# A change to a kernel

A Trainium2 kernel in Tile. Each change is traced through the code before it is run; then its result is given, and at the end why.

## The inputs

From the reference program:

~~~python
D_MODEL = 1024
BATCH = 1
SEQ = 512
DEPTH = 2
DEC_BATCH = 8
DEC_SEQ = 1
PAST_LEN = 2048
PAGE_SIZE = 128
N_A = DEPTH // 2
N_B = DEPTH - N_A
CONV_EXPAND = 2
D_CONV = CONV_EXPAND * D_MODEL
CONV_WIDTH = 3
N_HEADS = 16
HEAD_DIM = D_MODEL // N_HEADS
KV_HEADS = 4
GROUP = N_HEADS // KV_HEADS
D_ATTN = N_HEADS * HEAD_DIM
N_BRANCH = 3
CMP_STRIDE = 16
CMP_LEN = 2 * CMP_STRIDE
CMP_HIDDEN = HEAD_DIM
SEL_BLOCK = 64
SEL_TOPK = 16
WINDOW = 512
Q_BLOCK = 128
EPS = 1e-6
NEG = -1e30
FORCE = 1e9
SCALE = HEAD_DIM ** -0.5
kernel_name = 'yoco_shortconv_nsa_step'
_drawn_inputs = setup_inputs
def setup_inputs(seed: int = 0) -> dict:
    key = jax.random.key(seed)
    ks = jax.random.split(key, 20)
    n_pages = PAST_LEN // PAGE_SIZE
    n_used = DEC_BATCH * n_pages
    n_pool = n_used + max(1, n_used // 4)
    win_keep = min(WINDOW, PAST_LEN)
    def nrm(k, shape, scale):
        return jax.random.normal(k, shape, jnp.float32) * scale
    page_table = jax.random.permutation(ks[0], n_pool)[:n_used].reshape(DEC_BATCH, n_pages).astype(jnp.int32)
    return {
        'x_prompt': nrm(ks[1], (BATCH, SEQ, D_MODEL), 1.0),
        'x_sample': nrm(ks[2], (DEC_BATCH, DEC_SEQ, D_MODEL), 1.0),
        'cache_conv': nrm(ks[3], (N_A, DEC_BATCH, CONV_WIDTH - 1, D_CONV), 1.0),
        'cache_cmp_kv': nrm(ks[4], (n_pool, PAGE_SIZE, 2, KV_HEADS, HEAD_DIM), 1.0),
        'cache_sel_kv': nrm(ks[5], (n_pool, PAGE_SIZE, 2, KV_HEADS, HEAD_DIM), 1.0),
        'cache_win_kv': nrm(ks[6], (DEC_BATCH, win_keep, 2, KV_HEADS, HEAD_DIM), 1.0),
        'page_table': page_table,
        'norm_a': 1.0 + nrm(ks[7], (N_A, D_MODEL), 0.01),
        'conv_w_in': nrm(ks[8], (N_A, D_MODEL, 4 * D_CONV), D_MODEL ** -0.5),
        'conv_w': nrm(ks[9], (N_A, CONV_WIDTH, D_CONV), CONV_WIDTH ** -0.5),
        'conv_w_out': nrm(ks[10], (N_A, D_CONV, D_MODEL), D_CONV ** -0.5),
        'norm_kv': 1.0 + nrm(ks[11], (D_MODEL,), 0.01),
        'w_kv': nrm(ks[12], (D_MODEL, N_BRANCH * 2 * KV_HEADS * HEAD_DIM), D_MODEL ** -0.5),
        'cmp_pe': nrm(ks[13], (2, CMP_LEN, HEAD_DIM), 0.1),
        'cmp_w1': nrm(ks[14], (2, CMP_LEN * HEAD_DIM, CMP_HIDDEN), (CMP_LEN * HEAD_DIM) ** -0.5),
        'cmp_w2': nrm(ks[15], (2, CMP_HIDDEN, HEAD_DIM), CMP_HIDDEN ** -0.5),
        'norm_b': 1.0 + nrm(ks[16], (N_B, D_MODEL), 0.01),
        'w_qg': nrm(ks[17], (N_B, D_MODEL, 2 * D_ATTN + N_BRANCH * N_HEADS), D_MODEL ** -0.5),
        'w_o': nrm(ks[18], (N_B, D_ATTN, D_MODEL), D_ATTN ** -0.5),
        'norm_f': 1.0 + nrm(ks[19], (D_MODEL,), 0.01),
    }
def setup_inputs(seed=0):
    import zlib
    import numpy as np
    out = dict(_drawn_inputs(seed))
    spreads = {}
    factors = {'cache_cmp_kv': 2.849,
     'cache_sel_kv': 3.748,
     'norm_a': 3.998,
     'norm_kv': 28.914,
     'cmp_pe': 4.085,
     'norm_b': 8.0,
     'norm_f': 32.275}
    for name, (base, spread) in spreads.items():
        noise = np.random.default_rng([zlib.crc32(name.encode()), seed]).standard_normal(out[name].shape)
        drawn = base * np.exp(spread * noise) if base else spread * noise
        out[name] = __import__('jax').numpy.asarray(drawn.astype(out[name].dtype))
    for name, factor in factors.items():
        out[name] = (out[name] * factor).astype(out[name].dtype)
    return out
~~~

## The kernel

This version passes the check below. Parts that the changes do not touch are left out, as marked.

~~~python
from contextlib import ExitStack
import numpy as np
import concourse.bass as bass
import concourse.mybir as mybir
from concourse.masks import make_identity
F32 = mybir.dt.float32
F32R = mybir.dt.float32r
BF16 = mybir.dt.bfloat16
I32 = mybir.dt.int32
AF = mybir.ActivationFunctionType
ALU = mybir.AluOpType
AX = mybir.AxisListType
PSUM = bass.MemoryType.PSUM
DM = 1024
KT = 8
NT = 512
NS = 8
T = NT + NS
HT = T // 2
DC = 2048
EPS = 1e-6
SCALE = 0.125
NEG = -1e30
TOPK = 16
RK = 0.8
NR = 1
WN = 0
RV = 0.4
QORD = (0, 1, 2, 3)
RE = 0.8
FG = 2
SF = 2.0
WE = 13
CA = (1, 3)
TO = (4, 0, 1, 2, 3)
ZP = (0, 1, 2)
YP = (0, 1, 2)
SK = 1
PX = (1, 3, 5)
HV = ()
WL = 6
WJ = (1, 2, 4, 6)
CONSTS = (("grp", 128, 128), ("mem", 128, 30), ("mb", 128, 8), ("em", 128, 512), ("sel", 128, 32), ("mw", 128, 512),
          ("cm", 128, 128), ("lt", 128, 900))
NCONST = sum(c[2] for c in CONSTS)
def constants():
# ... lines 47 to 62 left out
    return np.ascontiguousarray(np.concatenate([np.asarray(c[nm], np.float32) for nm, _, _ in CONSTS], 1))
def dram(ap, offset, dims):
    return bass.AP(tensor=ap.tensor, offset=ap.offset + offset, ap=dims)
class Yoco:
    def __init__(self, tc, I, O):
        self.tc = tc
        self.nc = tc.nc
        self.I = I
        self.O = O
# ... lines 72 to 78 left out
    pr = None
    def split(self, hi, lo, src, scale=None):
        nc = self.nc
        if scale is None:
            nc.scalar.activation(hi, src, AF.Copy)
            nc.vector.tensor_tensor(lo, src, hi.bitcast(F32), op=ALU.subtract)
        else:
            nc.scalar.activation(hi, src, AF.Copy, scale=scale)
            nc.vector.scalar_tensor_tensor(lo, src, scale, hi.bitcast(F32), op0=ALU.mult, op1=ALU.subtract)
    def split_p(self, hi, lo, src):
        self.nc.scalar.activation(hi, src, AF.Copy)
        self.nc.gpsimd.tensor_tensor(lo, src, hi.bitcast(F32), op=ALU.subtract)
    def mm3(self, out, sh, sl, mh, ml, first, last):
        mm = self.nc.tensor.matmul
        mm(out, sh, mh, start=first, stop=False)
        mm(out, sl, mh, start=False, stop=False)
        mm(out, sh, ml, start=False, stop=last)
    def rsq(self, dst, src, n):
        nc = self.nc
        p = src.shape[0]
        nc.vector.tensor_scalar(dst, src, 1.0 / DM, EPS, op0=ALU.mult, op1=ALU.add)
        nc.gpsimd.tensor_tensor(dst, dst, self.mhalf[:p, :n], op=ALU.pow)
    def psum2(self):
        t = self.pm.tile([128, 2, 512], F32, name="mm", bufs=2)
        return t[:, :, 0:HT]
    def psum1(self):
        pool, name, bufs = self.ring[self.at_ring % len(self.ring)]
        self.at_ring += 1
        return pool.tile([128, 512], F32, name=name, bufs=bufs)
    def build(self):
        tc = self.tc
        self.left = lambda **k: tc.alloc_tile_pool(side="left", reuse_waits="tile", **k)
        self.right = lambda **k: tc.alloc_tile_pool(side="right", reuse_waits="tile", **k)
        self.ps = self.psum("ps")
# ... lines 113 to 116 left out
        self.OZS = self.hp.tile([128, KT, 40], F32R, name="OZS")
        self.hT = self.hp.tile([128, KT, T], F32, name="hT", tag="hT")
# ... lines 119 to 126 left out
        self.X16 = self.wp.tile([128, 2, KT, T], F32R, name="X16", tag="X16")
# ... lines 128 to 141 left out
        self.at = self.right(name="at", bufs=1)
# ... lines 143 to 154 left out
    def psum(self, name):
        return self.tc.alloc_tile_pool(name=name, bufs=1, space=PSUM, reuse_waits="tile")
    def slot(self, name, shape, dtype, tag):
        return self.gp.tile(shape, dtype, name=name, tag=tag)
    @staticmethod
    def weave(*gens):
        live = list(gens)
        acc = {}
        while live:
            for gw in list(live):
                g, w = gw
                acc[g] = acc.get(g, 0) + w
                while acc[g] >= 1:
                    acc[g] -= 1
                    if next(g, "end") == "end":
                        live.remove(gw)
                        break
    @staticmethod
    def mix(main, side, rate):
        acc = 0
        for _ in main:
            acc += rate
            while acc >= 1:
                acc -= 1
                next(side, None)
    @staticmethod
    def drain(side):
        for _ in side:
            pass
    def conv_steps(self):
        for jp in range(8):
            yield from self.conv_pair(jp)
            self.win_copy(jp)
            if jp == 7:
                self.conv_out()
            if jp in WJ:
                self.wo_prep(WJ.index(jp))
            if jp % 2 == 1:
                yield from self.w_out(jp // 2)
    def sample_steps(self):
        yield from self.sample_keys()
        yield from self.sample_values()
    def after_x(self):
        st = ExitStack()
        for i in self.x_done:
            st.enter_context(self.tc.issue_after(i.ins))
        return st
    def compress_steps(self):
        with self.after_x():
            self.conv_setup()
            self.w1_prep()
        for b in range(NS):
            yield from self.compress_sample(b)
    def setup(self):
        nc = self.nc
        I = self.I
        keep = self.keep
        self.ident = keep.tile([128, 128], F32, name="ident")
        make_identity(nc, self.ident)
        self.ones = keep.tile([128, 1], F32, name="ones")
        nc.vector.memset(self.ones, 1.0)
        self.r_h = keep.tile([128, 5], F32, name="r_h")
        self.mhalf = keep.tile([128, 8], F32, name="mhalf")
        nc.vector.memset(self.mhalf, -0.5)
        self.ptrow = keep.tile([1, 128], I32, name="ptrow")
        nc.gpsimd.dma_start(self.ptrow, dram(I["page_table"], 0, [[128, 1], [1, 128]]))
        io = self.cp.tile([128, KT], I32, name="io")
        nc.gpsimd.iota(io, pattern=[[1, KT]], base=0, channel_multiplier=KT)
        nc.vector.tensor_scalar(io, io, 63, None, op0=ALU.bitwise_and)
        self.iof = self.cp.tile([128, KT], F32, name="iof")
        nc.vector.tensor_copy(self.iof, io)
        self.cidx = keep.tile([128, NS, KT], I32, name="cidx")
# ... lines 227 to 229 left out
        for i, names in enumerate(((("norm_a", 8), ("conv_w", 48)), (("norm_kv", 8), ("norm_b", 8), ("cmp_pe", 32)))):
            n = sum(cnt for _, cnt in names)
            rows = self.cp.tile([64, 128], F32, name="rows%d" % i)
            cols = keep.tile([128, n], F32, name="cols%d" % i)
# ... lines 234 to 241 left out
    def columns(self, i):
        nc = self.nc
        cols, rows = self.cols[i], self.colrows[i]
        n = cols.shape[1]
        ps = self.psum1()
        nc.tensor.transpose(ps[:, :n], rows[:n, :], self.ident[:n, :n])
        nc.vector.tensor_copy(cols, ps[:, :n])
    def chunk_index(self):
        nc = self.nc
        pt = self.cp.tile([NS, 16], I32, name="pt")
        nc.gpsimd.dma_start(pt, self.I["page_table"])
        ptf = self.cp.tile([NS, 16], F32, name="ptf")
        nc.vector.tensor_copy(ptf, pt)
        pte = self.cp.tile([NS, 16, 8], F32, name="pte")
# ... lines 256 to 261 left out
    def col(self, nm, i):
        return self.colat[nm, i]
    def x_load(self):
        nc = self.nc
        I = self.I
        r = self.keep.tile([128, 5], F32, name="r_x")
        nc.vector.memset(r, 0.0)
        xt = [None] * 5
        for t in (4, 0, 1, 2, 3):
            x = self.cw.tile([128, DM], F32, name="xin%d" % t, tag="G" if t < 3 else "Gp", bufs=3 if t < 3 else 2)
# ... lines 272 to 276 left out
        for t in (4, 0, 1, 2, 3):
            p = 128 if t < 4 else NS
            junk = self.cw.tile([128, DM], BF16, name="xjunk", tag="th", bufs=2)
# ... lines 280 to 284 left out
        R = self.KX[0][:, :T]
# ... lines 286 to 310 left out
    def row_bcast(self, dst, r):
        nc = self.nc
        ps = self.psum1()
        for t in range(4):
            nc.tensor.transpose(ps[:, t * 128:(t + 1) * 128], r[:, t:t + 1].to_broadcast([128, 128]), self.ident)
        nc.vector.tensor_copy(dst[:, :NT], ps)
        ps = self.psum1()
        nc.tensor.transpose(ps[:, :NS], r[:NS, 4:5].to_broadcast([NS, 128]), self.ident[:NS, :NS])
        nc.vector.tensor_copy(dst[:, NT:], ps[:, :NS])
    def wload(self, srcs, scale=None, n=256, split=None):
        return self.wsplit(self.wraw(srcs, n), scale, split)
    def wraw(self, srcs, n=256):
        nc = self.nc
        raw = self.wtile("wraw", [128, 2048], F32, NR)
        r3 = raw[:, :KT * n].rearrange("p (a n) -> p a n", n=n) if n <= 256 else \
            raw.rearrange("p (a n) -> p a n", n=n)
        for off, w, src in srcs:
            (nc.sync if self.wide else nc.scalar).dma_start(r3[:, :, off:off + w], src)
        return r3
    def wtile(self, name, shape, dtype, n):
        i = self.at_w.get(name, 0)
        m = n + 1 if self.wide and n < (2 if name == "wraw" else 4) else n
        i %= m
        self.at_w[name] = (i + 1) % m
        if i >= n:
            return self.wq.tile(shape, dtype, name=name + "x", bufs=1)
        return self.wp.tile(shape, dtype, name=name, bufs=n)
    def wsplit(self, r3, scale, split=None):
        n = r3.shape[2]
        half = r3.shape[1] // 2
# ... lines 341 to 354 left out
    def conv_setup(self):
        nc = self.nc
        I = self.I
# ... lines 358 to 360 left out
        self.cbase = self.cp.tile([128, 16, NS], F32, name="cbase")
        self.uo = self.cp.tile([128, 16, 10], F32, name="uo")
        ps = self.psum1()
        for f in range(2):
            cc = self.cw.tile([128, 2, 8, 64], F32, name="G", tag="G", bufs=3).rearrange("p a b n -> p (a b n)")
# ... lines 366 to 369 left out
        cct = xp.tile([128, 16, NS, 2], F32, name="cct", bufs=1)
        nc.vector.tensor_copy(cct, ps[:, :256].rearrange("p (j b r) -> p j b r", b=NS, r=2))
        tmp = xp.tile([128, 16, NS], F32, name="cbt", bufs=1)
# ... lines 373 to 377 left out
    def gslot(self, j):
        g = self.GR[j % 8 // 4]
        return g[:, j % 4, 0, :], g[:, j % 4, 1, :]
    def conv_pair(self, jp):
        nc = self.nc
        I = self.I
        X = self.X16
        KX = self.KX
# ... lines 386 to 431 left out
    def win_copy(self, b):
        with self.tc.issue_after(self.marker.ins):
            self.nc.scalar.dma_start(dram(self.O["win_kv_s"], b * 512 * 512, [[7 * 512, 73], [1, 7 * 512]]),
                                     dram(self.I["cache_win_kv"], b * 512 * 512 + 512, [[7 * 512, 73], [1, 7 * 512]]))
    def w_out(self, grp):
        nc = self.nc
        I = self.I
# ... lines 439 to 460 left out
        acc = self.KX[6][:, :T]
# ... lines 462 to 475 left out
    def conv_out(self):
        nc = self.nc
        I, O = self.I, self.O
        for g in range(4):
# ... lines 480 to 485 left out
            nc.sync.dma_start(dram(O["conv_s"], DC + g * 512, [[2 * DC, NS], [1, 512]]), ob[2:10])
        nc.sync.dma_start(dram(O["conv_s"], 0, [[2 * DC, NS], [1, DC]]),
                          dram(I["cache_conv"], DC, [[2 * DC, NS], [1, DC]]))
    def w1_prep(self):
        nc = self.nc
        I = self.I
        cp = self.cp
        r5 = []
        for c in range(2):
            raw = self.cw.tile([128, 2, 8, 64], F32, name="G", tag="G", bufs=3)
            for f in range(2):
                nc.sync.dma_start(raw[:, f], dram(I["cmp_w1"], (c * 2 + f) * 65536, [[64, 128], [8192, KT], [1, 64]]))
            r5.append(raw)
        self.W1 = cp.tile([128, 2, 2, KT, 128], F32R, name="W1")
        for c in range(2):
            for f in range(2):
                e = slice(f * 64, f * 64 + 64)
                self.split(self.W1[:, 0, c, :, e], self.W1[:, 1, c, :, e], r5[c][:, f])
        self.pbias = self.keep.tile([64, 2], F32, name="pbias")
        ps = self.psum1()
        for c in range(2):
# ... lines 507 to 509 left out
            red = self.cp.tile([128, 64], F32, name="red", bufs=2)
# ... lines 511 to 513 left out
        w2 = cp.tile([128, 2, 64], F32, name="w2raw")
        for d in range(2):
            nc.sync.dma_start(w2[d * 64:(d + 1) * 64], dram(I["cmp_w2"], 0, [[64, 64], [4096, 2], [1, 64]]))
        self.W2 = cp.tile([128, 2, 2, 2, 64], F32R, name="W2")
        for d in range(2):
            self.split(self.W2[:, 0, :, d, :], self.W2[:, 1, :, d, :], w2)
        self.KKd = nc.dram_tensor("kk_scratch", (4, 128, 2, 1024), F32, kind="Internal").ap()
        self.VTd = nc.dram_tensor("vt_scratch", (4, 128, 2, 512), F32, kind="Internal").ap()
        self.WOd = nc.dram_tensor("wo_scratch", (4, 128, 2, 2, 1024), F32, kind="Internal").ap()
        self.KCd = nc.dram_tensor("kc_scratch", (NS, 128, 2, 128), F32, kind="Internal").ap()
        self.VCd = nc.dram_tensor("vc_scratch", (NS, 128, 256), F32, kind="Internal").ap()
    def compress_sample(self, b):
# ... lines 526 to 528 left out
        acc = [self.ps.tile([128, 512], F32, name="acc0", bufs=1), self.ps.tile([128, 512], F32, name="acc1", bufs=1)]
        for kt in range(KT):
            G = cp.tile([128, 2, 8, 64], F32, name="G", tag="G", bufs=3)
            nc.gpsimd.indirect_dma_start(out=G.rearrange("p i c d -> p (i c d)"), out_offset=None, in_=table,
                                         in_offset=bass.IndirectOffsetOnAxis(ap=self.cidx[:, b, kt:kt + 1], axis=0))
            Gp = cp.tile([128, 8, 128], F32, name="Gp", tag="Gp", bufs=2)
            src = G.rearrange("p i c d -> p c i d")
# ... lines 536 to 540 left out
            for c in range(2):
# ... lines 542 to 544 left out
                th = cp.tile([128, 512], F32R, name="th", tag="th", bufs=2)
                tl = cp.tile([128, 512], F32R, name="tl", tag="tl", bufs=2)
                self.split(th, tl, ps)
                self.mm3(acc[c], self.W1[:, 0, c, kt], self.W1[:, 1, c, kt], th, tl, kt == 0, kt == KT - 1)
            yield
# ... lines 550 to 552 left out
    def compress_tail(self, acc, c, n, b):
# ... lines 554 to 557 left out
        t = cp.tile([64, 512], F32, name="ct", bufs=1)
        t = t[:, :4 * n].rearrange("p (h n) -> p h n", h=4)
        nc.scalar.activation(t, a[64:128], AF.Copy)
        pre = cp.tile([64, 512], F32, name="cpre", bufs=1)
        p3 = pre[:, :4 * n].rearrange("p (h n) -> p h n", h=4)
        nc.gpsimd.memset(p3[:, :, m:n], 0.0)
        nc.vector.tensor_tensor(p3[:, :, :m], a[0:64, :, 0:m], t[:, :, 1:n], op=ALU.add)
        pre = pre[:, :4 * n]
        nc.scalar.activation(pre, pre, AF.Silu, bias=self.pbias[:, c:c + 1])
        HL = cp.tile([128, 512], F32R, name="chl", bufs=1)[:, :4 * n]
        nc.scalar.activation(HL[0:64], pre, AF.Copy)
        nc.vector.tensor_tensor(HL[64:128], pre, HL[0:64].bitcast(F32), op=ALU.subtract)
        ps = self.psum1()
        if c == 0:
# ... lines 572 to 574 left out
            p3 = ps[:, :4 * n].rearrange("p (h n) -> p h n", h=4)
            if b is None:
                self.split(self.KC[:, 0], self.KC[:, 1], p3)
            else:
                kc = cp.tile([128, 2, 128], F32, name="kc", bufs=1)
                for o in range(2):
                    nc.scalar.activation(kc[o * 64:(o + 1) * 64],
                                         p3[o * 64:(o + 1) * 64].rearrange("p (a o) n -> p a o n", o=2)[:, :, o, :],
                                         AF.Copy)
                nc.sync.dma_start(self.KCd[b], kc)
        else:
            for h in range(4):
# ... lines 587 to 589 left out
            vc = cp.tile([128, 256], F32, name="vc", bufs=1)
            v3 = vc[:n].rearrange("p (h d) -> p h d", d=64)
            nc.scalar.activation(v3, p4[:, 0], AF.Copy)
            nc.vector.tensor_tensor(v3, p4[:, 1], v3, op=ALU.add)
            if b is None:
                self.split(self.VC[0:32, :, 0:64], self.VC[0:32, :, 64:128], v3)
                for o in range(1, 4):
                    nc.gpsimd.tensor_copy(self.VC[o * 32:o * 32 + 32], self.VC[0:32].bitcast(F32))
            else:
                nc.sync.dma_start(self.VCd[b], vc)
    def kv_init(self):
        nc = self.nc
        self.SZ = self.slot("SZ", [128, KT, T], F32, "gr0")
        self.RB = self.slot("RB", [128, T], F32, "kx0")
        self.VC = self.slot("VC", [128, 4, 128], F32R, "kx1")
        self.KC = self.slot("KC", [128, 2, 4, 32], F32R, "kx2")
        XS = self.XS = self.slot("XS", [128, KT, 40], F32R, "kx5")
        self.gt = self.slot("gt", [128, 4, 48], F32, "kx6")
        self.KN = self.keep.tile([128, 2, 2, NS], F32, name="KN")
        self.fg = self.keep.tile([128, 3], F32, name="fg")
        self.CD = []
        nc.gpsimd.memset(self.OZS.bitcast(F32), 0.0)
        X = self.X16 = self.wp.tile([128, 2, KT, T], F32R, name="X16", tag="X16")
        for k in range(KT):
# ... lines 614 to 618 left out
    def h_store(self):
        nc = self.nc
        self.hd = nc.dram_tensor("h_scratch", (T, DM), F32, kind="Internal").ap()
        for t in range(5):
            p = 128 if t < 4 else NS
            for s in range(2):
# ... lines 625 to 627 left out
                ht = self.cw.tile([128, 512], F32, name="ht", tag="tl" if s else "th", bufs=2)
# ... lines 629 to 633 left out
                yield
    def kv_load(self, br, c):
        return self.wraw([(0, 256, dram(self.I["w_kv"], br * 512 + c * 256, [[1536, 128], [128 * 1536, KT], [1, 256]]))])
    def kv_work(self, br, c, wt):
        nc = self.nc
        O = self.O
        X = self.X16
        XS = self.XS
# ... lines 642 to 644 left out
        if br == 0:
            CD = self.cw.tile([128, 4, 256], F32, name="CD", tag="G", bufs=3)
            self.CD.append(CD)
        else:
            CD = self.kvp.tile([128, 4, 256], F32, name="kvt", bufs=2)
            self.kvt = CD
        for tp in range(2):
            ps2 = self.pm.tile([128, 2, 512], F32, name="mm", bufs=2)
# ... lines 653 to 666 left out
        ps = self.psum1()
# ... lines 668 to 671 left out
        kvs = self.keep.tile([NS, 256], F32, name="kvs", bufs=1)
# ... lines 673 to 689 left out
    def kv_first(self):
        for c in range(2):
            yield from self.kv_work(0, c, self.wsplit(self.kv_load(0, c), "norm_kv"))
    def prompt_compress(self):
        for c in range(2):
            yield from self.compress_prompt(self.CD[c], c)
    def kvz_steps(self):
        items = [(self.kv_load, self.kv_work, (br, c), "norm_kv") for br in (1, 2) for c in range(2)]
        items += [(self.z_load, self.z_work, (hp, gp), "norm_b") for hp in range(2) for gp in range(2)]
        load = lambda i: items[i][0](*items[i][2])
# ... lines 700 to 702 left out
        for i, (_, work, a, _) in enumerate(items):
            if i + 1 < len(items):
                nxt = self.wsplit(raw, items[i + 1][3])
            if i + 2 < len(items):
                raw = load(i + 2)
            for _ in work(*a, wt):
# ... lines 709 to 714 left out
    def kv_prep(self, br, c, kvt):
        nc = self.nc
        if c == 0:
            for kvh in range(4):
                kd = self.kvp.tile([128, 4, 2, 64], F32, name="kd", bufs=1)
                nc.gpsimd.tensor_copy(kd, kvt[:, :, kvh * 64:kvh * 64 + 64][:, :, None, :].to_broadcast([128, 4, 2, 64]))
                yield
                ps = self.psum1()
                for t in range(4):
                    nc.tensor.transpose(ps[:, t * 128:(t + 1) * 128], kd[:, t].rearrange("p u d -> p (u d)"), self.ident)
                st = self.kvp.tile([128, 2, 512], F32R, name="st", bufs=2)
                self.split(st[:, 0], st[:, 1], ps)
                nc.gpsimd.dma_start(dram(self.KKd, kvh * 128 * 2048 + (2 - br) * 512, [[2048, 128], [1024, 2], [1, 512]]),
                                    st.bitcast(F32))
                yield
        else:
            for h2 in range(2):
                st = self.kvp.tile([128, 2, 512], F32R, name="st", bufs=2)
                s4 = st.rearrange("p h (t n) -> p h t n", t=4)
                self.split_p(s4[:, :, :, 0:64], s4[:, :, :, 64:128],
                             kvt[:, :, h2 * 128:(h2 + 1) * 128].rearrange("p t (h d) -> p h t d", h=2))
                nc.gpsimd.dma_start(dram(self.VTd, h2 * 2 * 128 * 1024 + (br - 1) * 512,
                                         [[1024, 128], [128 * 1024, 2], [1, 512]]), st.bitcast(F32))
                yield
    def compress_prompt(self, CD, c):
        nc = self.nc
        TP = [self.cw.tile([128, KT, 4, 32], F32R, name="TP%d" % s, tag="Gp", bufs=2) for s in range(2)]
        for hp in range(2):
# ... lines 743 to 745 left out
            for h2 in range(2):
                v = ps[h2 * 64:(h2 + 1) * 64].rearrange("p (n k i) -> p i k n", k=KT, i=2)
                for i in range(2):
                    q = slice(i * 64, (i + 1) * 64)
                    self.split(TP[0][q, :, 2 * hp + h2, :], TP[1][q, :, 2 * hp + h2, :], v[:, i])
            yield
        acc = self.ps.tile([128, 512], F32, name="acc%d" % c, bufs=1)
# ... lines 753 to 759 left out
    def product(self, wt, g2, m):
        X = self.X16
        ps = self.psum2()
        for k in range(KT):
            wh, wl = wt[k // 4]
            for half in range(2):
                s = slice(half * HT, (half + 1) * HT)
                self.mm3(ps[:m, half, :], wh[:, k % 4, g2 * 128:g2 * 128 + m], wl[:, k % 4, g2 * 128:g2 * 128 + m],
                         X[:, 0, k, s], X[:, 1, k, s], k == 0, k == KT - 1)
            if k % 2:
                yield
        return ps
    def qz_load(self, base, hp, gp):
        return self.wraw([(g * 128 + h2 * 64, 64,
                           dram(self.I["w_qg"], base + hp * 512 + h2 * 256 + gp * 128 + g * 64,
                                [[2096, 128], [128 * 2096, KT], [1, 64]]))
                          for g in range(2) for h2 in range(2)])
    def z_load(self, hp, gp):
        return self.qz_load(1072, hp, gp)
    def z_work(self, hp, gp, wt):
        nc = self.nc
        two = lambda ap: ap.rearrange("p (a n) -> p a n", a=2)
        for g2 in range(2):
            ps = yield from self.product(wt, g2, 128)
            z = self.SZ[:, hp * 4 + gp * 2 + g2, :]
            nc.vector.tensor_tensor(two(z), ps, two(self.RB), op=ALU.mult)
            nc.scalar.activation(z, z, AF.Silu)
    def q_steps(self):
        nc = self.nc
        I = self.I
        QA = self.hp.tile([128, 2, 4, NT], F32R, name="QA", tag="hT")
        QB = self.slot("QB", [128, 2, 4, NT], F32R, "gr1")
        self.QK = [QA[:, 0], QA[:, 1], QB[:, 0], QB[:, 1]]
        self.QS = self.keep.tile([128, KT, NS], F32, name="QS")
        two = lambda ap: ap.rearrange("p (a n) -> p a n", a=2)
        for hp in range(2):
            for gp in range(2):
                wt = self.wsplit(self.qz_load(0, hp, gp), "norm_b")
                for g2 in range(2):
# ... lines 799 to 803 left out
                    for h2 in range(2):
                        a = slice(h2 * 64, h2 * 64 + 64)
                        o = slice(64 - h2 * 64, 128 - h2 * 64)
                        QK = self.QK[hp * 2 + h2]
                        nc.scalar.activation(QK[a, g], q[a, :NT], AF.Copy)
                        nc.vector.tensor_tensor(QK[o, g], q[a, :NT], QK[a, g].bitcast(F32), op=ALU.subtract)
        wt = self.wload([(0, 48, dram(I["w_qg"], 1024, [[2096, 128], [128 * 2096, KT], [1, 48]]))], "norm_b", n=48)
        ps = yield from self.product(wt, 0, 48)
# ... lines 812 to 814 left out
        ps = self.psum1()
# ... lines 816 to 819 left out
        gs = self.keep.tile([NS, 48], F32, name="gs")
        nc.vector.tensor_copy(gs, ps[:NS, 192:240])
        gd = nc.dram_tensor("gate_scratch", (NS, 48), F32, kind="Internal").ap()
        nc.sync.dma_start(gd, gs)
        nc.sync.dma_start(self.fg, dram(gd, 0, [[3, 128], [1, 3]]))
    def load_consts(self, pool, names):
        o = 0
        for nm, p, w in CONSTS:
            if nm in names:
                t = self.cst[nm] = pool.tile([p, w], F32, name="c_" + nm)
                self.nc.sync.dma_start(t, dram(self.I["consts"], o, [[NCONST, p], [1, w]]))
            if nm == "lt":
                self.lt_at = o
            o += w
    def attention(self, side):
        self.px = self.psum("px")
        self.ring = [(self.ps, "tr", 2), (self.px, "tx", 2)]
        self.pr = self.left(name="pr", bufs=1)
        self.load_consts(self.pr, ("mw", "cm"))
        self.PB = [self.pr.tile([128, 512], F32R, name="pb%d" % i) for i in range(2)]
        for t in self.PB:
            self.nc.gpsimd.memset(t.bitcast(F32), 0.0)
        acc = 0
        out = None
        for _ in self.prompt_steps():
            if out is None and self.last_head:
                self.drain(side)
                self.at.release()
                self.ow = self.right(name="ow", bufs=1)
                out = self.out_steps()
# ... lines 850 to 855 left out
        self.ow.release()
        self.pr.release()
        self.px.release()
        self.ps.release()
    def psum_s(self):
        return self.px.tile([128, 512], F32, name="s", bufs=2)
    def prompt_steps(self):
        tiles = [(kvh, qt) for kvh in range(4) for qt in QORD]
        prev = None
        self.done = []
        heads = {}
        ahead = self.prompt_head(0, heads)
        for i, (kvh, qt) in enumerate(tiles):
            if qt == QORD[0]:
                for _ in ahead:
                    yield
                self.last_head = kvh == 3
            elif qt == QORD[1] and kvh < 3:
                ahead = self.prompt_head(kvh + 1, heads)
            H = heads[kvh]
            P = []
            scores = self.prompt_scores(H, kvh, qt, P)
            if prev:
                acc = 0
                for k, _ in enumerate(self.prompt_values(*prev)):
                    acc += SF * 4 / (2 * tiles[i - 1][1] + 3)
                    while acc >= 1:
                        acc -= 1
                        next(scores, None)
                    if k % 2 and qt != QORD[0]:
                        next(ahead, None)
                    yield
            for _ in scores:
                yield
            prev = (heads[kvh], kvh, qt, P)
            self.last_scores = i == len(tiles) - 1
            yield
        yield from self.prompt_values(*prev)
    def prompt_head(self, kvh, heads):
        nc = self.nc
        at = self.pr
        KK = at.tile([128, 2, 1056], F32R, name="KK", bufs=2)
        VT = at.tile([128, 2, 4, 128], F32R, name="VT", bufs=2)
        heads[kvh] = (KK, VT)
        for s in range(2):
            nc.vector.tensor_copy(KK[:, s, 0:32], self.KC[:, s, kvh, :].bitcast(F32))
        nc.gpsimd.dma_start(KK[:, :, 32:].bitcast(F32), self.KKd[kvh])
        nc.gpsimd.dma_start(VT.rearrange("p b t d -> p b (t d)").bitcast(F32), self.VTd[kvh])
        yield
    def prompt_scores(self, H, kvh, qt, P):
        nc = self.nc
        at = self.pr
        KK = H[0]
        qs = slice(qt * 128, (qt + 1) * 128)
        W = 128 * (qt + 1)
        MW = self.cst["mw"][:, 512 - W:]
        CM = self.cst["cm"][:, qt * 32:qt * 32 + 32]
        QK = self.QK[kvh][:, :, qs]
        st = at.tile([128, 3, 4, 3], F32, name="pst", bufs=2)
        mx, l, f = st[:, 0], st[:, 1], st[:, 2]
        PC = at.tile([128, 4, 32], F32, name="PC", bufs=3)
        apart = qt in CA
        if apart:
            psc = self.psum1()
            for g in range(4):
                for s in range(2):
                    nc.tensor.matmul(psc[:, g * 32:g * 32 + 32], QK[:, g], KK[:, s, 0:32], start=s == 0, stop=s == 1)
            for g in range(4):
                nc.vector.tensor_tensor_reduce(out=PC[:, g], in0=psc[:, g * 32:g * 32 + 32], in1=CM, scale=-SCALE,
                                               scalar=1e28, op0=ALU.add, op1=ALU.min, accum_out=mx[:, g, 0:1])
        for g in range(4):
            pw = self.psum_s()
            ranges = []
            if apart:
                win = pw[:, :W]
                ranges += [(win, slice(32, 32 + W))]
            else:
                win, cmp_ = pw[:, 32:32 + W], pw[:, 0:32]
                ranges.append((pw[:, :32 + W], slice(0, 32 + W)))
            if qt < 2:
                b = 0 if apart else 32
# ... lines 937 to 943 left out
            p = at.tile([128, 2, 384 + 128 * (qt % 2)], F32, name="pp%d" % (qt % 2), bufs=4)
# ... lines 945 to 953 left out
            if g == (0 if apart else 3):
                nc.gpsimd.tensor_tensor(PC, PC, mx[:, :, 0:1].to_broadcast([128, 4, 32]), op=ALU.subtract)
                nc.scalar.activation(PC, PC, AF.Exp, scale=-1.0)
                nc.vector.tensor_reduce(l[:, :, 0], PC, axis=AX.X, op=ALU.add)
            if g % FG == FG - 1:
                gs = slice(g - FG + 1, g + 1)
                last = g == (FG - 1 if apart else 3)
                bs = [(gs, slice(1, 3))] + ([(slice(0, 4), slice(0, 1))] if last else [])
                gates = self.gt[:, qt, kvh * 12:kvh * 12 + 12].rearrange("p (g b) -> p g b", b=3)
                for gs, b in bs:
                    nc.vector.tensor_scalar(f[:, gs, b], l[:, gs, b], 1e-30, None, op0=ALU.max)
                    nc.vector.reciprocal(f[:, gs, b], f[:, gs, b])
                for g2 in range(g - FG + 1, g + 1):
                    for i in range(2):
                        nc.gpsimd.tensor_scalar(P[g2][:, i, :W], P[g2][:, i, :W], f[:, g2, i + 1:i + 2],
                                                gates[:, g2, i + 1:i + 2], op0=ALU.mult, op1=ALU.mult)
                if last:
                    nc.vector.tensor_tensor(f[:, :, 0], f[:, :, 0], gates[:, :, 0], op=ALU.mult)
                    nc.gpsimd.tensor_tensor(PC, PC, f[:, :, 0:1].to_broadcast([128, 4, 32]), op=ALU.mult)
            if g == 3:
                P.append(PC)
            yield
    def prompt_values(self, H, kvh, qt, P):
        nc = self.nc
        at = self.pr
        hp, h2 = divmod(kvh, 2)
        qs = slice(qt * 128, (qt + 1) * 128)
        VT = H[1]
        blocks = []
        for b in range(2):
            for t in range(qt + 1):
                blocks.append(([P[g][:, b, t * 128:(t + 1) * 128] for g in range(4)], 128, VT[:, b, t]))
        blocks.append((None, 128, self.VC[:, kvh]))
        acc = self.ps.tile([128, 512], F32, name="acc0", bufs=1)
        for i, (src, n, v) in enumerate(blocks):
            ps = self.psum1()
            if src:
                for g in range(4):
                    nc.tensor.transpose(ps[:, g * 128:(g + 1) * 128], src[g], self.ident)
                ph = at.tile([128, 512], F32R, name="pth", bufs=3)
                pl = at.tile([128, 512], F32R, name="ptl", bufs=3)
                self.split(ph, pl, ps)
            else:
                nc.tensor.transpose(ps[:, :128], P[4].rearrange("p g n -> p (g n)"), self.ident)
                ph, pl = self.PB
                for g in range(4):
                    r = slice(g * 32, g * 32 + 32)
                    c = slice(g * 128, g * 128 + 128)
                    self.split(ph[r, c], pl[r, c], ps[r, :128])
            nc.tensor.matmul(acc, v, ph, start=i == 0, stop=False)
            nc.tensor.matmul(acc, v, pl, start=False, stop=i == len(blocks) - 1)
            yield
        a = slice(h2 * 64, h2 * 64 + 64)
        o = slice(64 - h2 * 64, 128 - h2 * 64)
        t1 = self.slot("ot", [128, 512], F32, "kx0")
        nc.scalar.activation(t1[a], acc[o], AF.Copy)
        nc.vector.tensor_tensor(t1[a], acc[a], t1[a], op=ALU.add)
        sz = self.SZ[a, hp * 4:hp * 4 + 4, qs]
        nc.gpsimd.tensor_tensor(sz, sz, t1[a].rearrange("p (g n) -> p g n", g=4), op=ALU.mult)
        if kvh == 3:
            self.done.append(qt)
    def sample_setup(self):
        self.cst = {}
        self.load_consts(self.at, ("grp", "mem", "mb", "em", "sel"))
        self.S = self.at.tile([128, 2704], F32, name="S")
    def raw_t(self):
        self.n_raw += 1
        if self.pr and self.n_raw % (3 + SK) >= 3:
            return self.pr.tile([128, 4, 256], F32, name="skv2", bufs=SK)
        return self.at.tile([128, 4, 256], F32, name="skv", bufs=3)
    def raw_v(self):
        self.n_val += 1
        if self.n_val % 3 == 0:
            return self.raw_t()
        return self.at.tile([128, 2, 512], F32, name="kt", bufs=4).rearrange("p a (b n) -> p (a b) n", b=2)
    def sample_keys(self):
        nc = self.nc
        at = self.at
        I = self.I
        cst = self.cst
        S = self.S
        raw_t = self.raw_t
        QF = at.tile([128, 2, 128], F32, name="QF")
        QZ = at.tile([128, 2, NS, 32], F32, name="QZ")
        sm = at.tile([128, 16], F32, name="sm")
        mb = at.tile([128, 32], F32, name="mblk")
# ... lines 1040 to 1043 left out
        for kvh in range(4):
# ... lines 1045 to 1052 left out
        def scores(out, par, rhs, first, last):
            one = None
            for hp in (1, 0):
                for j in (3, 0, 1, 2):
                    with self.tc.issue_after(one.ins) if one else ExitStack():
                        m = nc.tensor.matmul(out[j * 32:j * 32 + 32], QZ[:, hp, 2 * j + par], rhs(j, hp),
                                             start=first and hp == 1, stop=last and hp == 0)
                    one = one or m
# ... lines 1061 to 1063 left out
        acc = self.ps.tile([128, 512], F32, name="acc1", bufs=1)
# ... lines 1065 to 1076 left out
        ps = self.psum1()
# ... lines 1078 to 1080 left out
        ps = self.psum1()
# ... lines 1082 to 1084 left out
        ps = self.psum1()
# ... lines 1086 to 1103 left out
        for br in range(2):
            base = 2056 * br
            for c in range(4 if br == 0 else 1):
                d = S[:, base + c * 512:base + (c + 1) * 512]
                acc = self.ps.tile([128, 512], F32, name="acc1", bufs=1)
                for par in range(2):
                    for half in range(2):
                        kt = []
                        for i in range(2):
                            raw = raw_t()
                            pair = at.tile([128, 2, 512], F32, name="kt", bufs=4)
# ... lines 1115 to 1157 left out
    def sample_values(self):
        nc = self.nc
        at = self.at
        cst = self.cst
        S = self.S
        raw_t = self.raw_t
        OS = at.tile([128, KT, NS], F32, name="OS")
        PT = at.tile([128, 22, 128], F32, name="PT")
# ... lines 1166 to 1178 left out
        for br in range(2):
# ... lines 1180 to 1184 left out
        acc = self.ps.tile([128, 512], F32, name="acc1", bufs=1)
        for par in range(2):
            def values(t, rhs, after=None):
                first = after
                for j in (3, 0, 1, 2):
                    with self.tc.issue_after(first.ins) if first else ExitStack():
                        m = nc.tensor.matmul(acc[j * 32:j * 32 + 32, par * 256:par * 256 + 256],
                                             PT[:, t, j * 32:j * 32 + 32], rhs(j),
                                             start=par == 0 and t == 20, stop=par == 1 and t == 18)
                    first = first or m
                return first
# ... lines 1196 to 1213 left out
        ps = self.ps.tile([128, 512], F32, name="acc1", bufs=1)
# ... lines 1215 to 1220 left out
        yield
    def pages(self, raw, at, n, kv):
        nc = self.nc
        _, vals = nc.values_load_multi_w_load_instructions(
            self.ptrow[0:1, at:at + n], engines=[mybir.EngineType.SP], min_val=0, max_val=159,
            skip_runtime_bounds_check_because="page numbers are rows of the pool")
        for pg, v in enumerate(vals):
            src = self.I["cache_sel_kv"][bass.ds(v, 1)].rearrange("a t c h d -> (a t) c (h d)")[:, kv, :]
            nc.sync.dma_start(raw[:, pg, :], src)
    def load_keys(self, raw, br, bs, pg):
        for i, b in enumerate(bs):
            r = raw[:, 2 * i:2 * i + 2]
            if br == 0:
                self.pages(r, b * 16 + pg, 2, 0)
            else:
                self.nc.sync.dma_start(r, dram(self.I["cache_win_kv"], (b * 512 + pg * 128) * 512,
                                               [[512, 128], [128 * 512, 2], [1, 256]]))
    def load_values(self, raw, br, par, pg):
        if br == 0:
            for j in range(4):
                self.pages(raw[:, j:j + 1], (2 * j + par) * 16 + pg, 1, 1)
        else:
            self.nc.sync.dma_start(raw, dram(self.I["cache_win_kv"], (par * 512 + pg * 128) * 512 + 256,
                                             [[512, 128], [2 * 512 * 512, 4], [1, 256]]))
    def psum_o(self):
        pool, name, bufs = ((self.ps, "acc1", 1), (self.px, "tx", 2), (self.px, "tx", 2))[self.at_out % 3]
        self.at_out += 1
        return pool.tile([128, 512], F32, name=name, bufs=bufs)
    def wo_prep(self, cc):
        raw = self.wtile("wraw", [128, 2048], F32, NR)
        r3 = raw.rearrange("p (a n) -> p a n", n=256)
        for hp in range(2):
            for h2 in range(2):
                self.nc.sync.dma_start(r3[h2 * 64:(h2 + 1) * 64, hp * 4:hp * 4 + 4, :],
                                       dram(self.I["w_o"], (hp * 512 + h2 * 256) * DM + cc * 256,
                                            [[DM, 64], [64 * DM, 4], [1, 256]]))
        for hp, parts in enumerate(self.wsplit(r3, None, self.split_p)):
            for s, x in enumerate(parts):
                self.nc.sync.dma_start(self.WOd[cc, :, s, hp], x.rearrange("p a n -> p (a n)").bitcast(F32))
    def out_steps(self):
        nc = self.nc
        I, O = self.I, self.O
        op = self.ow
        self.ring = [(self.ps, "tr", 2)]
        W = self.W = []
        spare = self.pr.tile([128, 2, 4, 128], F32R, name="VT", bufs=2)
        zs = self.pr.tile([128, 2, 1056], F32R, name="KK", bufs=2)
        nf = op.tile([128, DM], F32, name="nf")
        nc.sync.dma_start(nf, dram(I["norm_f"], 0, [[0, 128], [1, DM]]))
        for cc in range(4):
            w = self.hp.tile([128, 2, 2, 4, 256], F32R, name="wo0", tag="hT") if cc == 0 else \
                op.tile([128, 2, 2, 4, 256], F32R, name="wo", bufs=3)
# ... lines 1273 to 1276 left out
        zl1 = self.pr.tile([128, 4, 256], F32R, name="skv2", bufs=SK)
        flat = lambda ap: ap.rearrange("p (k n) -> p k n", k=KT)
        Z = [(flat(zs[:, 0, :1024]), flat(zs[:, 1, :1024])),
             (flat(spare.rearrange("p b t d -> p (b t d)")), flat(zl1.rearrange("p a n -> p (a n)")))]
        iz = 0
        for t in TO:
            n = 128 if t < 4 else NS
            final = t == TO[-1]
            y = op.tile([128, DM], F32, name="y", bufs=2)
            nc.sync.dma_start(y[:n], self.hd[t * 128:t * 128 + n])
            ss = op.tile([128, 5], F32, name="ss", bufs=2)
# ... lines 1288 to 1305 left out
            for cc in range(4):
# ... lines 1307 to 1323 left out
                junk = op.tile([128, 256], BF16, name="yj", bufs=1)
# ... lines 1325 to 1340 left out
    def out_half(self, ps, zh, zl, cc, hp):
        h, l = self.W[cc]
        for g in range(4):
            kt = hp * 4 + g
            self.mm3(ps, zh[:, kt], zl[:, kt], h[:, hp, g], l[:, hp, g], kt == 0, kt == KT - 1)
_OUTS = (("y_p", (1, 512, 1024)), ("y_s", (8, 1, 1024)), ("conv_p", (1, 1, 2, 2048)), ("conv_s", (1, 8, 2, 2048)),
# ... lines 1347 to 1349 left out
def kernel(**inputs):
# ... lines 1351 to 1354 left out
    arrays, I, O = {}, {}, {}
    named = {k: np.ascontiguousarray(v) for k, v in inputs.items()}
    named["consts"] = constants()
    for name, a in named.items():
        arrays[f"in_{name}"] = a
        I[name] = nc.dram_tensor(f"in_{name}", a.shape, mybir.dt.from_np(a.dtype), kind="ExternalInput").ap()
    for name, shape in _OUTS:
        O[name] = nc.dram_tensor(f"out_{name}", shape, F32, kind="ExternalOutput").ap()
# ... lines 1363 to 1367 left out
~~~

## The check

Each version is built for the chip and then run in the instruction-level simulator with its race detector on. The run must end, and the outputs must be finite and agree with the reference within bounds. A version can fail by a data race, a semaphore race, a deadlock, NaN or inf, wrong values, a read of memory that it has not written, or a refusal by the build. The simulator fills memory that was never written with NaN and refuses most reads of bytes that still belong to an earlier tile. Tile gives a tile its slot at its first write; tiles of one tag take their slots in the order in which the code first writes them, while other ready work may be reordered; a deadlock over slots is found when the kernel is built. The race detector takes semaphore waits and drains, with what follows from them, as order. Queue order serves between TensorE's matmuls and transposes, except in the row-tile case below; on another engine it does not order a compute instruction's write after an earlier compute instruction's read, whatever the distance. It also counts as data races, when nothing orders them, two engines on one PSUM bank and 32-partition quadrant, reads included; two matmuls from different row tiles of one tiling mode into one bank and quadrant; and two Pool instructions in which different Q7 cores both read or both write the same 16 partitions, the cores being counted from each operand's start partition. A wait on an engine's compute instruction covers its earlier compute instructions. Most reads of SBUF or PSUM bytes last written under another tensor's name are refused, padding included.

## Change 1, to the kernel above

~~~diff
--- before.py
+++ after.py
@@ -34,7 +34,7 @@
 CA = (1, 3)
 TO = (4, 0, 1, 2, 3)
 ZP = (0, 1, 2)
-YP = (0, 1, 2)
+YP = (0, 1, 2, 4)
 SK = 1
 PX = (1, 3, 5)
 HV = ()
@@ -517,7 +517,7 @@
         self.W2 = cp.tile([128, 2, 2, 2, 64], F32R, name="W2")
         for d in range(2):
             self.split(self.W2[:, 0, :, d, :], self.W2[:, 1, :, d, :], w2)
-        self.KKd = nc.dram_tensor("kk_scratch", (4, 128, 2, 1024), F32, kind="Internal").ap()
+        self.KKd = nc.dram_tensor("kk_scratch", (4, 128, 2, 1056), F32, kind="Internal").ap()
         self.VTd = nc.dram_tensor("vt_scratch", (4, 128, 2, 512), F32, kind="Internal").ap()
         self.WOd = nc.dram_tensor("wo_scratch", (4, 128, 2, 2, 1024), F32, kind="Internal").ap()
         self.KCd = nc.dram_tensor("kc_scratch", (NS, 128, 2, 128), F32, kind="Internal").ap()
@@ -575,6 +575,9 @@
             p3 = ps[:, :4 * n].rearrange("p (h n) -> p h n", h=4)
             if b is None:
                 self.split(self.KC[:, 0], self.KC[:, 1], p3)
+                for h in range(4):
+                    nc.sync.dma_start(dram(self.KKd, h * 128 * 2112, [[2112, 128], [1056, 2], [1, 32]]),
+                                      self.KC[:, :, h, :].bitcast(F32))
             else:
                 kc = cp.tile([128, 2, 128], F32, name="kc", bufs=1)
                 for o in range(2):
@@ -724,7 +727,7 @@
                     nc.tensor.transpose(ps[:, t * 128:(t + 1) * 128], kd[:, t].rearrange("p u d -> p (u d)"), self.ident)
                 st = self.kvp.tile([128, 2, 512], F32R, name="st", bufs=2)
                 self.split(st[:, 0], st[:, 1], ps)
-                nc.gpsimd.dma_start(dram(self.KKd, kvh * 128 * 2048 + (2 - br) * 512, [[2048, 128], [1024, 2], [1, 512]]),
+                nc.gpsimd.dma_start(dram(self.KKd, kvh * 128 * 2112 + 32 + (2 - br) * 512, [[2112, 128], [1056, 2], [1, 512]]),
                                     st.bitcast(F32))
                 yield
         else:
@@ -836,8 +839,8 @@
         self.ring = [(self.ps, "tr", 2), (self.px, "tx", 2)]
         self.pr = self.left(name="pr", bufs=1)
         self.load_consts(self.pr, ("mw", "cm"))
-        self.PB = [self.pr.tile([128, 512], F32R, name="pb%d" % i) for i in range(2)]
-        for t in self.PB:
+        self.VB = [self.pr.tile([128, 4, 128], F32R, name="vb%d" % i) for i in range(2)]
+        for t in self.VB:
             self.nc.gpsimd.memset(t.bitcast(F32), 0.0)
         acc = 0
         out = None
@@ -897,9 +900,10 @@
         KK = at.tile([128, 2, 1056], F32R, name="KK", bufs=2)
         VT = at.tile([128, 2, 4, 128], F32R, name="VT", bufs=2)
         heads[kvh] = (KK, VT)
-        for s in range(2):
-            nc.vector.tensor_copy(KK[:, s, 0:32], self.KC[:, s, kvh, :].bitcast(F32))
-        nc.gpsimd.dma_start(KK[:, :, 32:].bitcast(F32), self.KKd[kvh])
+        nc.gpsimd.dma_start(KK.bitcast(F32), self.KKd[kvh])
+        for g in range(4):
+            r = slice(g * 32, g * 32 + 32)
+            nc.gpsimd.tensor_copy(self.VB[kvh % 2][r, g, :], self.VC[r, kvh, :].bitcast(F32))
         nc.gpsimd.dma_start(VT.rearrange("p b t d -> p b (t d)").bitcast(F32), self.VTd[kvh])
         yield
     def prompt_scores(self, H, kvh, qt, P):
@@ -983,7 +987,7 @@
         for b in range(2):
             for t in range(qt + 1):
                 blocks.append(([P[g][:, b, t * 128:(t + 1) * 128] for g in range(4)], 128, VT[:, b, t]))
-        blocks.append((None, 128, self.VC[:, kvh]))
+        blocks.append((None, 128, self.VB[kvh % 2]))
         acc = self.ps.tile([128, 512], F32, name="acc0", bufs=1)
         for i, (src, n, v) in enumerate(blocks):
             ps = self.psum1()
@@ -995,13 +999,16 @@
                 self.split(ph, pl, ps)
             else:
                 nc.tensor.transpose(ps[:, :128], P[4].rearrange("p g n -> p (g n)"), self.ident)
-                ph, pl = self.PB
-                for g in range(4):
-                    r = slice(g * 32, g * 32 + 32)
-                    c = slice(g * 128, g * 128 + 128)
-                    self.split(ph[r, c], pl[r, c], ps[r, :128])
+                ph, pl = (at.tile([128, 128], F32R, name="pb%d" % x, bufs=2) for x in range(2))
+                self.split(ph, pl, ps[:, :128])
+                for x in (ph, pl):
+                    for g in range(4):
+                        nc.tensor.matmul(acc[:, g * 128:g * 128 + 128], v[:, g], x, start=False,
+                                         stop=x is pl and g == 3)
+                yield
+                continue
             nc.tensor.matmul(acc, v, ph, start=i == 0, stop=False)
-            nc.tensor.matmul(acc, v, pl, start=False, stop=i == len(blocks) - 1)
+            nc.tensor.matmul(acc, v, pl, start=False, stop=False)
             yield
         a = slice(h2 * 64, h2 * 64 + 64)
         o = slice(64 - h2 * 64, 128 - h2 * 64)
~~~

### Trace

1. The hunks, in order.
- `YP` gains 4. Its use is not printed.
- `KKd` rows grow from 1024 to 1056 words per half: shape (4, 128, 2, 1056).
- `compress_tail`, `b is None`, `c == 0`: four sync-queue DMAs from `KC[:, :, h, :]` into columns 0:32 of `KKd[h]`.
- `kv_prep`: store offset gains 32, strides become 2112 and 1056.
- `attention`: `PB` (two [128, 512]) is replaced by `VB` (two [128, 4, 128]), zeroed on Pool.
- `prompt_head`: the VectorE copies of `KC` go; one DMA fills all of `KK`; four Pool copies from `VC` into `VB[kvh % 2]`.
- `prompt_values`: the last block takes `VB[kvh % 2]`.
- Last block: new tiles `pb0`, `pb1` [128, 128], `bufs=2`, in `pr`; one `split`; eight matmuls into 128-column parts of `acc` (`acc0`); `stop` moves to the last one.

2. Is every word of `KKd` written, in bounds? A head spans 128 × 2112 words, a row 2 × 1056. The new DMA writes columns 0:32 of both halves; the source `KC[:, :, h, :]` is [128, 2, 32], matching `[[2112,128],[1056,2],[1,32]]`. `kv_prep` with br = 2 writes 32:544, with br = 1 writes 544:1056. For kvh = 3, partition 127, half 1 the end is 3·270336 + 127·2112 + 1056 + 1056 = 1081344 = 4·270336, exactly the tensor's end. The three ranges tile each half without overlap. In `KK` the layout is compressed keys, then br 2, then br 1, as before, so the slices in `prompt_scores` keep their meaning. Both sides are F32 through `bitcast`, so no cast is asked of the sync queue.

3. Is the DRAM round trip ordered? The write `dram(self.KKd, ...)` keeps `tensor=ap.tensor`, and `self.KKd[kvh]` is the same tensor. Tile records read-after-write edges per access and emits the semaphores; the load overlaps columns 0:32 and is traced later. `KKd` is declared in `w1_prep`, before any `compress_tail`. The DMA reads `KC` directly after the `split` that writes `KC[:, 0]` on ScalarE and `KC[:, 1]` on VectorE, and waits on both. The call order in `build` is left out, but the removed line read `KC` in `prompt_head`, so `compress_prompt` was traced before it.

4. Does the new product equal the old one? `ps[:, :128]` holds rows (g, n), columns q. Old: `ph[r_g, c_g]` held rows of group g, zeros elsewhere, and `acc[m, g·128+q] = Σ_n VC[32g+n, kvh, m]·ps[32g+n, q]`. New: `v[:, g]` is [128, 128], non-zero only in rows 32g:32g+32, where it equals `VC[r, kvh, :]`; the moving operand is the full [128, 128] `ph` or `pl`. The sum over 128 rows leaves the same 32 terms, into the same columns. Off-diagonal rows are finite probabilities times zeros. The zeros come from the memset of all of `VB`; later copies touch only `[r, g, :]`. `VC` partitions 32:128 are filled by the copies in `compress_tail`.

5. PSUM accumulation flags. Block 0 has `start=True` over all 128 partitions and 512 columns, then everything else has `start=False`. Blocks number 2(qt+1)+1, so 3 for qt = 0 and 9 for qt = 3; the `None` block is never first. The Trainium skill, page PSUM — Partial Sum Buffer, states that a matmul without the first flag adds where the written bit is set; block 0 set every column, so the eight narrow matmuls add. It also states that the last flag has no observable effect. `stop` sits on columns 384:512 only, the last matmul in program order; the readers `acc[o]` and `acc[a]` cover all columns and depend on all the writers. All eight use 128 contraction rows and 128 output partitions, so no row tiles arise. A builder check on `stop` per column range cannot be seen; the printed `values` likewise stops only on the `par == 1` columns of its bank.

6. Is `VB[kvh % 2]` overwritten too early? `ahead = prompt_head(kvh+1)` is created at tile (kvh, 1) and first advanced at k = 1 of `prompt_values(kvh, 0)`. It writes `VB[(kvh+1) % 2]`. The last reader of that buffer is `prompt_values(kvh-1, 3)`, traced in full during tile (kvh, 0), where `qt != QORD[0]` is false and `ahead` is not advanced. Numbers: head 0 fills VB0 at tile (0,0); head 1 fills VB1 at (0,1); values (0,3) read VB0 at (1,0); head 2 fills VB0 at (1,1); head 3 fills VB1 at (2,1), after values (1,3) at (2,0). Each write follows its last reader in trace order, and Tile adds the write-after-read wait against TensorE.

7. Does `VC` survive until head 3's copy? It sits in slot `kx1`; the old code read it even later, in values (3,3). `t1` uses `kx0`. `KC` in `kx2` is now released earlier, which only frees a slot.

8. The Pool copies and Q7 cores. Copy g reads and writes partitions 32g:32g+32, both operands starting alike. Counted from the start partition, 32g:32g+16 belongs to core 0 and the rest to core 1. The memset of `VB` starts at 0, so partitions 32:48 belong to core 2, while copy g = 1 writes them as core 0. The bytes overlap, so Tile has a write-after-write edge and owns the semaphore. The check also counts different cores on the same 16 partitions. Copies of one head use disjoint partitions; copies of different heads use the same core mapping. Unlinked neighbours include 128-partition Pool work: the memset of the other `VB`, and the `tensor_scalar`/`tensor_tensor` scaling of `P` and `PC`. These touch other tiles and no common bytes. If the rule ignored bytes, the 64-partition `sz` multiply starting at 64 beside that same scaling would meet it; since this is a comparison only, the point stays as residual risk.

9. Legality and slots. A Pool copy SBUF to SBUF, F32 view in and F32R out, is an engine op, with no PSUM operand. `split` reads `ps` on ScalarE, then on VectorE after `hi` is written, which orders the two on that bank. `pb0`/`pb1` are read by matmuls in the same block and release at once, so two slots cannot cycle. `pr` space: old 2 × 2048 B; new 2 × 2048 B plus 4 × 512 B, a growth of 2048 B per partition; the total cannot be formed from the printed lines.

10. `YP`: the lines using it are left out (no printed use).

11. Weighing. Addresses, values and accumulation close in steps 2 to 6. No fault is certain. Possible ones, in order met: a space refusal from 2 KiB more in `pr`; a Pool core race from step 8; the unseen use of `YP`. The riskiest new access is the Pool write into `VB[kvh % 2]`, closed in order by `if k % 2 and qt != QORD[0]`. The version is expected to pass.

Verdict before the run: it passes the check (chance of passing: 66 in 100).

### Result

The version passed the check.

## Why change 1 passed

A near version failed with a data race:

~~~text
PsumBankConflict: PSUM bank conflict (core 0): PE WRITE(acc0_11164) and the earlier PE WRITE(acc0_11164) both use PSUM bank 2, partitions 0-31, and nothing orders them: the earlier instruction is PE instruction #7128 and engine PE is only synchronized with PE instructions through #7118. PSUM collision: two Tensor Engine matmuls from different row tiles (stationary operands at SBUF partitions 0 and 32, tiling mode 32x128) write the same PSUM bank quadrant (partitions 0-127 and 0-127) without ordering. The PE array runs different row tiles of one tiling mode concurrently; on trn2 this is NRT error 1004 (PSUM_COLLISION) at 4 or more fp32 columns per matmul and silently wrong sums at 1-2 columns [cut]
~~~

From that version to this one:

~~~diff
--- before.py
+++ after.py
@@ -840,4 +840,7 @@
         self.pr = self.left(name="pr", bufs=1)
         self.load_consts(self.pr, ("mw", "cm"))
+        self.VB = [self.pr.tile([128, 4, 128], F32R, name="vb%d" % i) for i in range(2)]
+        for t in self.VB:
+            self.nc.gpsimd.memset(t.bitcast(F32), 0.0)
         acc = 0
         out = None
@@ -899,4 +902,7 @@
         heads[kvh] = (KK, VT)
         nc.gpsimd.dma_start(KK.bitcast(F32), self.KKd[kvh])
+        for g in range(4):
+            r = slice(g * 32, g * 32 + 32)
+            nc.gpsimd.tensor_copy(self.VB[kvh % 2][r, g, :], self.VC[r, kvh, :].bitcast(F32))
         nc.gpsimd.dma_start(VT.rearrange("p b t d -> p b (t d)").bitcast(F32), self.VTd[kvh])
         yield
@@ -982,5 +988,5 @@
             for t in range(qt + 1):
                 blocks.append(([P[g][:, b, t * 128:(t + 1) * 128] for g in range(4)], 128, VT[:, b, t]))
-        blocks.append((None, 128, self.VC[:, kvh]))
+        blocks.append((None, 128, self.VB[kvh % 2]))
         acc = self.ps.tile([128, 512], F32, name="acc0", bufs=1)
         for i, (src, n, v) in enumerate(blocks):
@@ -998,6 +1004,5 @@
                 for x in (ph, pl):
                     for g in range(4):
-                        r = slice(g * 32, g * 32 + 32)
-                        nc.tensor.matmul(acc[:, g * 128:g * 128 + 128], v[r], x[r], start=False,
+                        nc.tensor.matmul(acc[:, g * 128:g * 128 + 128], v[:, g], x, start=False,
                                          stop=x is pl and g == 3)
                 yield
~~~

The weak place is the group of eight matmuls in `prompt_values` that write `acc[:, g * 128:g * 128 + 128]`. `acc0` is [128, 512] fp32, one bank, and every matmul writes all 128 partitions.

The near version used `v[r], x[r]`: 32 contraction rows starting at partitions 0, 32, 64, 96, so four row tiles. The message names stationary operands at partitions 0 and 32, tiling mode 32x128, bank 2; with `r = slice(g * 32, g * 32 + 32)` these are g = 0 and g = 1. Their columns are disjoint, but the bank and quadrants are shared.

The rule stands in the message and in the Trainium skill, page PSUM — Partial Sum Buffer: different row tiles must not write one bank at once, and software must order them. At 128 columns per matmul the message gives error 1004 on trn2.

The passing line is `nc.tensor.matmul(acc[:, g * 128:g * 128 + 128], v[:, g], x, ...)`. Both operands span 128 partitions from 0, so one row tile remains, and the check accepts TensorE queue order. The group selection moves into `VB`: the memset zeroes it, and the copy fills only `[r, g, :]`, so 96 rows add zero and the same 32 terms remain. A run on the chip: not run.

The trace in hindsight. Step 5 decided it: "no row tiles arise".

Step 6 holds: while `prompt_values(kvh-1, 3)` is traced, `ahead` is head kvh's generator, which ran out during the tiles of head kvh-1, so nothing advances whatever `qt != QORD[0]` gives. Step 11 is false in "closed in order by `if k % 2 and qt != QORD[0]`": the order comes from `elif qt == QORD[1] and kvh < 3`, which creates the next head one tile later. Step 11 also left the eight matmuls out of its ranking.

Steps 3, 9 and 10 rested on left-out lines; steps 5 and 8 left guesses open. The pass settles, for the check only, the 2048 B growth, `stop`, the Pool cores and `YP`.

To carry over. When a change splits a matmul into per-group matmuls that write one PSUM bank and quadrant, check the start partition and row count of the operands: 32-row slices at different partitions are different row tiles and, in one tiling mode and when nothing orders them, collide even on disjoint columns, while zero-padded 128-row operands stay one tile.
